# A change to a kernel

A Trainium2 kernel in Tile for eight cores. Each change is traced through the code before it is run; then its result is given, and at the end why.

## The inputs

From the reference program:

~~~python
D_MODEL = 1024
BATCH = 1
SEQ = 512
DEPTH = 1
CTX_LEN = 256
GRID_W = 64
N_ATTN_HEADS = 16
QK_NOPE_DIM = 64
QK_ROPE_DIM = 32
V_HEAD_DIM = 64
Q_LORA_RANK = 384
KV_LORA_RANK = 256
ROPE_THETA = 10000.0
Q_BLOCK = 128
ATTN_SCALE = (QK_NOPE_DIM + QK_ROPE_DIM) ** -0.5
N_SSD_HEADS = 16
SSD_HEAD_DIM = 64
SSD_GROUPS = 2
HEADS_PER_GROUP = N_SSD_HEADS // SSD_GROUPS
SSD_STATE = 128
SSD_CONV = 5
SSD_CHUNK = 128
D_INNER = N_SSD_HEADS * SSD_HEAD_DIM
GN = SSD_GROUPS * SSD_STATE
XBC_WIDTH = D_INNER + 2 * GN
ATTN_WIDTH = N_ATTN_HEADS * V_HEAD_DIM
MIX_WIDTH = ATTN_WIDTH + D_INNER
D_FF = 2816
FFN_CONV = 3
N_MOD = 6
EPS = 1e-6
IN_SPLITS = (Q_LORA_RANK, KV_LORA_RANK, QK_ROPE_DIM, D_INNER, XBC_WIDTH, 2 * N_SSD_HEADS)
IN_WIDTH = sum(IN_SPLITS)
IN_OFFSETS = tuple(int(o) for o in np.cumsum(IN_SPLITS)[:-1])
kernel_name = "hybrid_mla_ssd_diffusion_layer"
~~~

The reference program's inputs, by name, type and shape, before any split over the cores:

~~~text
x: bfloat16 [1, 512, 1024]
c: bfloat16 [1, 1024]
ctx: bfloat16 [1, 256, 1024]
c_ctx: bfloat16 [1024]
w_mod: bfloat16 [1, 1024, 6144]
b_mod: bfloat16 [1, 6144]
mix_pre_norm: bfloat16 [1, 1024]
mix_post_norm: bfloat16 [1, 1024]
w_in: bfloat16 [1, 1024, 3264]
q_norm: bfloat16 [1, 384]
w_q_up: bfloat16 [1, 384, 1536]
kv_norm: bfloat16 [1, 256]
w_kv_up: bfloat16 [1, 256, 2048]
ssd_conv_w: bfloat16 [1, 5, 1536]
ssd_conv_b: bfloat16 [1, 1536]
ssd_a_log: bfloat16 [1, 2, 16]
ssd_dt_bias: bfloat16 [1, 2, 16]
ssd_d: bfloat16 [1, 16]
ssd_norm: bfloat16 [1, 1024]
w_out: bfloat16 [1, 2048, 1024]
ffn_pre_norm: bfloat16 [1, 1024]
ffn_post_norm: bfloat16 [1, 1024]
w_up: bfloat16 [1, 1024, 5632]
ffn_conv_w: bfloat16 [1, 3, 2816]
ffn_conv_b: bfloat16 [1, 2816]
w_down: bfloat16 [1, 2816, 1024]
~~~

## The kernel

This version passes the check below. Parts that the changes do not touch are left out, as marked.

~~~python
from contextlib import ExitStack
import ml_dtypes
import numpy as np
import concourse.bass as bass
from concourse import mybir
BF = mybir.dt.bfloat16
F32 = mybir.dt.float32
AF = mybir.ActivationFunctionType
ALU = mybir.AluOpType
AXX = mybir.AxisListType.X
GROUPS = [list(range(8))]
AX = ("core_a", "core_b", "hbm")
EPS = 1e-6
ATTN_SCALE = 96 ** -0.5
SET_LNEXP = "natural_log_exp_and_others"
SET_SILU = "silu_and_others"
SET_GELU = "gelu_and_others"
def input_shard_spec():
    return {
        "c": (None, AX),
        "c_ctx": (AX,),
        "w_mod": (None, AX, None),
    }
PERM = {"woS", "woA", "wu", "xr", "cst", "ones", "eps", "one1", "st", "va", "vb", "junk", "m25", "gcol", "s1", "Gb0", "Gb1", "dgF",
        "pair", "gpad", "fcw", "fcb", "snv", "ssdG", "ssdW", "atG"}
SHARE = {"PT0": "g0", "PT1": "g1", "xt0": "g0", "xt1": "g1", "sqk": "sq", "sqq": "sq"}
C_I, C_TRF, C_TRB, C_SLF, C_SLB, C_MNF, C_MNB, C_NI, C_PAIR, C_NTF, C_NTB = [128 * i for i in range(11)]
C_N = 128 * 11
def _const_pack():
    i = np.arange(128)
    r, c = i[:, None], i[None, :]
    m = np.zeros((128, C_N), np.float32)
    m[:, C_I:C_I + 128] = r == c
# ... lines 34 to 44 left out
def _rope_pack():
    t = np.arange(512)
    row, col = (t // 64).astype(np.float32), (t % 64).astype(np.float32)
    inv = (10000.0 ** (-np.arange(0, 16, 2, dtype=np.float32) / 16)).astype(np.float32)
    ar, ac = row[:, None] * inv, col[:, None] * inv
    ang = np.concatenate([ar, ar, ac, ac], -1).T
    m = np.zeros((128, 1024), np.float32)
    m[0:64, 0:512] = 1.0
    m[64:96, 0:512] = np.cos(ang)
    m[96:128, 0:512] = np.sin(ang)
    m[64:96, 512:1024] = np.sin(ang)
    return m.astype(ml_dtypes.bfloat16)
def _sel_pack():
    m = np.zeros((8, 32, 4), np.float32)
    for r in range(8):
        for d in range(2):
            for g in range(2):
                m[r, d * 16 + g * 8 + r, d * 2 + g] = 1.0
    return m
def kernel(tc, ins, outs):
    nc = tc.nc
    out = outs[0]
    V, S, P, T, SP = nc.vector, nc.scalar, nc.gpsimd, nc.tensor, nc.sync
    es = ExitStack()
    with es:
# ... lines 70 to 74 left out
        def tl(name, shape, dt=BF):
            if name in SHARE:
                return cur[0].tile(shape, dt, name=name, tag=SHARE[name])
            return (sb if name in PERM else cur[0]).tile(shape, dt, name=name)
        def pt1(name, dt=F32):
            return ps1.tile([128, 512] if dt == F32 else [128, 1024], dt, name=name, tag="p1")
        def pt2(name, dt=F32):
            return ps2.tile([128, 1024] if dt == F32 else [128, 2048], dt, name=name, tag="p2")
        es.enter_context(tc.manual_schedule(engines={mybir.EngineType.Activation, mybir.EngineType.DVE, mybir.EngineType.PE, mybir.EngineType.Pool, mybir.EngineType.SP}))
        S.preload_act_table_set(SET_LNEXP)
        SZ = [128, 128, 96]
        wm0 = tl("wm0", [128, 2048])
        hM = tl("hM", [128, 8, 512])
        hC = tl("hC", [128, 8, 256])
        wA = tl("wA", [128, 8, 128])
        wB = tl("wB", [128, 8, 128])
        wX = tl("wX", [128, 8, 128])
        wZ = tl("wZ", [128, 8, 128])
        preBC = tl("preBC", [128, 776])
        preX = tl("preX", [128, 776])
        dgX = tl("dgX", [128, 5, 128])
        dgB = tl("dgB", [128, 5, 32])
        ckvS = tl("ckvS", [32, 768])
        cqS = tl("cqS", [48, 512])
        sB = tl("sB", [128, 768])
        sC = tl("sC", [128, 512])
        krt = tl("krt", [128, 2, 512])
        dtS = tl("dtS", [128, 768], F32)
        m01g = tl("m01g", [128, 8, 32], F32)
        m01s = tl("m01s", [128, 32], F32)
        wm1 = tl("wm1", [128, 4096])
        xts = [tl(f"xt{i}", [128, 3, 1024]) for i in range(2)]
        def xt(t):
            return xts[t // 3][:, t % 3, :]
        cT = tl("cT", [128, 2])
        cst = tl("cst", [128, C_N])
        va_rows = tl("va_rows", [56, 128])
        vb_rows = tl("vb_rows", [37, 128])
        ctab = nc.inline_tensor(_const_pack(), name="ctab")
        SP.dma_start(out=cT[:, 0:1], in_=ins["c"].rearrange("o k -> k o"))
        SP.dma_start(out=cT[:, 1:2], in_=ins["c_ctx"].rearrange("(k o) -> k o", o=1))
        SP.dma_start(out=va_rows[0:48, :], in_=ins["b_mod"][0].rearrange("(a b) -> a b", b=128))
        SP.dma_start(out=va_rows[48:56, :], in_=ins["mix_pre_norm"][0].rearrange("(a b) -> a b", b=128))
        SP.dma_start(out=wm0[:], in_=ins["w_mod"][0, :, 0:2048])
        SP.dma_start(out=xt(0), in_=ins["x"][0, 0:128, :])
        SP.dma_start(out=cst[:, 0:128], in_=ctab[:, 0:128])
        SP.dma_start(out=xt(1), in_=ins["x"][0, 128:256, :])
        for t in (2, 3):
            SP.dma_start(out=xt(t), in_=ins["x"][0, 128 * t:128 * t + 128, :])
        for t in (4, 5):
            SP.dma_start(out=xt(t), in_=ins["ctx"][0, 128 * t - 512:128 * t - 384, :])
        pid = SP.partition_id()
        wi = ins["w_in"][0].rearrange("(k p) c -> p k c", p=128)
        SP.dma_start(out=wA[:, :, 64:96], in_=wi[:, :, 640:672])
        SP.dma_start(out=wA[:, :, 0:32], in_=wi[:, :, bass.ds(pid * 32 + 384, 32)])
        SP.dma_start(out=wA[:, :, 32:64], in_=wi[:, :, bass.ds(pid * 32 + 2720, 32)])
        SP.dma_start(out=wA[:, :, 96:128], in_=wi[:, :, 3232:3264])
        SP.dma_start(out=wB[:, :, 0:48], in_=wi[:, :, bass.ds(pid * 48, 48)])
        SP.dma_start(out=wB[:, :, 96:128], in_=wi[:, :, bass.ds(pid * 32 + 2976, 32)])
        for g in range(2):
            SP.dma_start(out=wX[:, :, 64 * g:64 * g + 64], in_=wi[:, :, bass.ds(pid * 64 + 1696 + 512 * g, 64)])
        rope = tl("rope", [128, 1024])
        rtab = nc.inline_tensor(_rope_pack(), name="rtab")
        SP.dma_start(out=rope[:], in_=rtab[:, :])
        for g in range(2):
            SP.dma_start(out=wZ[:, :, 64 * g:64 * g + 64], in_=wi[:, :, bass.ds(pid * 64 + 672 + 512 * g, 64)])
        wkv_raw = tl("wkv_raw", [128, 2, 256])
        wkvv = ins["w_kv_up"][0].rearrange("(r j p) c -> r j p c", r=8, j=2)
        for j in range(2):
            SP.dma_start(out=wkv_raw[:, j, :], in_=wkvv[:, j, :, bass.ds(pid * 256, 256)])
        wq_raw = tl("wq_raw", [128, 3, 192])
        wqv = ins["w_q_up"][0].rearrange("(r j p) c -> r j p c", r=8, j=3)
        for j in range(3):
            SP.dma_start(out=wq_raw[:, j, :], in_=wqv[:, j, :, bass.ds(pid * 192, 192)])
        SP.dma_start(out=cst[:, 128:C_N], in_=ctab[:, 128:C_N])
        woS = tl("woS", [128, 8, 1024])
        woA = tl("woA", [128, 8, 1024])
        wu = tl("wu", [128, 8, 704])
        ident = cst[:, C_I:C_I + 128]
        ones = tl("ones", [128, 512])
        eps = tl("eps", [128, 1], F32)
        one1 = tl("one1", [128, 1], F32)
        gpad = tl("gpad", [128, 3, 514])
        vx = tl("vx", [128, 6, 2, 128])
        kT = [tl(f"kT{h}", [97, 768]) for h in range(2)]
        qT = [tl(f"qT{h}", [97, 512]) for h in range(2)]
        V.memset(ones[:], 1.0)
        V.memset(eps[:], EPS)
        V.memset(one1[:], 1.0)
        def warm(n, w=512):
            pdum = pt1("pdum")
            for i in range(n):
                T.matmul(pdum[:, 0:w], lhsT=ones[:, 0:128], rhs=ones[:, 0:w], start=True, stop=True)
        warm(11)
        junk = tl("junk", [128, 1024])
        junkV = tl("junkV", [128, 1024])
        st = tl("st", [128, 16], F32)
        rs = tl("rs", [128, 32], F32)
        ce = tl("ce", [128, 2], F32)
        cs = tl("cs", [128, 2])
        cw5 = tl("cw5", [6, 192])
        hvr = tl("hvr", [1, 12])
        sel = tl("sel", [128, 4], F32)
        ppid = P.partition_id()
        pA = pt2("pA")
        block1 = tc.collective(replica_groups=GROUPS, shared_outs=[m01g[:]], sems=1)
        cc = block1.__enter__()
        S.activation(out=ce[:], in_=cT[:], func=AF.Exp, scale=-1.0)
        V.tensor_scalar(out=ce[:], in0=ce[:], scalar1=1.0, scalar2=None, op0=ALU.add)
        V.reciprocal(ce[:], ce[:])
        V.tensor_tensor(cs[:], ce[:], cT[:], op=ALU.mult)
        pm = pt1("pm")
        for j in range(16):
            T.matmul(pm[:, 2 * j:2 * j + 2], lhsT=wm0[:, 128 * j:128 * j + 128], rhs=cs[:], start=True, stop=True)
        T.matmul(pm[:, 64:120], lhsT=va_rows[:], rhs=ident[0:56, 0:56], start=True, stop=True)
        va = tl("va", [128, 56], F32)
        vb = tl("vb", [128, 37], F32)
        bm, n_mixpre = va[:, 0:48], va[:, 48:56]
        n_ffnpre, n_mixpost, n_ffnpost, qnv, snv = (vb[:, a:a + n] for a, n in ((0, 8), (8, 8), (16, 8), (24, 5), (29, 8)))
        S.activation(out=junk[:], in_=xt(0), func=AF.Square, accum_out=rs[:, 0:1])
        V.tensor_copy(m01s[:], pm[:, 0:32])
        V.tensor_copy(va[:], pm[:, 64:120])
        inc = cc.remote_dma_broadcast_einops(m01g[:], m01s[:], remote_sem=cc.sems[0], repeat="R p f -> S p R f")
        cc.wait_inc(cc.sems[0], inc, acquire=[m01g[:]])
        scw, scb = ins["ssd_conv_w"][0], ins["ssd_conv_b"]
        for a, w, m, o in ((128, 32, 32, 1024), (160, 32, 32, 1280), (0, 64, 64, 0), (64, 64, 64, 512)):
            P.dma_start(out=cw5[0:5, a:a + w], in_=scw[:, bass.ds(ppid * m + o, w)])
            P.dma_start(out=cw5[5:6, a:a + w], in_=scb[0:1, bass.ds(ppid * m + o, w)])
        P.memset(wB[:, :, 48:64], 0.0)
        for t0 in (0, 16):
            P.tensor_scalar(out=wB[:, :, 64 + t0:72 + t0], in0=wA[:, :, 72 + t0:80 + t0], scalar1=-1.0, scalar2=None, op0=ALU.mult)
            P.tensor_copy(wB[:, :, 72 + t0:80 + t0], wA[:, :, 64 + t0:72 + t0])
        block1.__exit__(None, None, None)
        ckvG = tl("ckvG", [128, 2, 768])
        cqG = tl("cqG", [128, 3, 512])
        BG = tl("BG", [128, 2, 768])
        CG = tl("CG", [128, 2, 512])
# ... lines 212 to 215 left out
        P.dma_start(out=sel[96:128, :], in_=seltab[bass.ds(ppid, 1), :, :].rearrange("o a b -> (o a) b"))
        dtb = ins["ssd_dt_bias"][0].rearrange("d (g r) -> r d g", g=2)
        alg = ins["ssd_a_log"][0].rearrange("d (g r) -> r d g", g=2)
        dsk = ins["ssd_d"].rearrange("o (g r) -> r o g", g=2)
        with nc.allow_non_contiguous_dma(reason="small"):
            P.dma_start(out=hvr[:, 0:4].rearrange("p (o d g) -> p o d g", o=1, g=2), in_=dtb[bass.ds(ppid, 1), :, :].unsqueeze(0))
            P.dma_start(out=hvr[:, 4:8].rearrange("p (o d g) -> p o d g", o=1, g=2), in_=alg[bass.ds(ppid, 1), :, :].unsqueeze(0))
            P.dma_start(out=hvr[:, 8:10], in_=dsk[bass.ds(ppid, 1), 0, :])
        for n, k in enumerate(("ffn_pre_norm", "mix_post_norm", "ffn_post_norm")):
            P.dma_start(out=vb_rows[8 * n:8 * n + 8, :], in_=ins[k][0].rearrange("(a b) -> a b", b=128))
        P.dma_start(out=vb_rows[24:27, :].rearrange("j (r p) -> j r p", r=8), in_=ins["q_norm"][0].rearrange("(r j p) -> j r p", r=8, j=3))
        P.dma_start(out=vb_rows[27:29, :].rearrange("j (r p) -> j r p", r=8), in_=ins["kv_norm"][0].rearrange("(r j p) -> j r p", r=8, j=2))
        P.dma_start(out=vb_rows[29:37, :].rearrange("r (g p) -> r g p", g=2), in_=ins["ssd_norm"][0].rearrange("(g r p) -> r g p", g=2, r=8))
        for h in range(2):
            P.memset(kT[h][96:97, :], 1.0)
        P.memset(vx[:], 1.0)
        for t in (preBC, preX):
            for a, b in ((0, 2), (514, 518), (774, 776)):
                P.memset(t[:, a:b], 0.0)
        P.memset(gpad[:, :, 0:1], 0.0)
        P.memset(gpad[:, :, 513:514], 0.0)
        xb = [pt1(f"xb{i}", BF) for i in range(4)]
        xk = [xb[k // 2][:, 512 * (k % 2):512 * (k % 2) + 512] for k in range(8)]
        KO = [0, 2, 1, 3, 4, 6, 5, 7]
        pC = pt2("pC", BF)
        ck = [pC[:, 256 * k:256 * k + 256] for k in range(8)]
        def sq_split(t):
            a = 18 + 2 * t
            S.activation(out=junk[:, 0:512], in_=xt(t)[:, 0:512], func=AF.Square, accum_out=rs[:, a:a + 1])
            V.tensor_tensor_reduce(out=junkV[:, 0:512], in0=xt(t)[:, 512:1024], in1=xt(t)[:, 512:1024], scale=1.0, scalar=0.0,
                                   op0=ALU.mult, op1=ALU.add, accum_out=rs[:, a + 1:a + 2])
            V.tensor_tensor(rs[:, t:t + 1], rs[:, a:a + 1], rs[:, a + 1:a + 2], op=ALU.add)
        def rstd(t, n=1):
            S.activation(out=rs[:, 6 + t:6 + t + n], in_=rs[:, t:t + n], func=AF.Ln, scale=1.0 / 1024, bias=eps[:])
            S.activation(out=rs[:, 12 + t:12 + t + n], in_=rs[:, 6 + t:6 + t + n], func=AF.Exp, scale=-0.5)
            for e in range(t, t + n):
                V.tensor_scalar(out=xt(e), in0=xt(e), scalar1=rs[:, 12 + e:13 + e], scalar2=None, op0=ALU.mult)
        def xtr(e):
            for k in range(8):
                dst = xk[k][:, 128 * e:128 * e + 128] if e < 4 else ck[k][:, 128 * e - 512:128 * e - 384]
                T.transpose(dst, xt(e)[:, 128 * k:128 * k + 128], ident)
        def warm_A(n):
            for i in range(n):
                T.matmul(pA[:, 0:512], lhsT=ones[:, 0:128], rhs=ones[:], start=True, stop=True)
        warm_A(4)
        rstd(0)
        xtr(0)
        warm_A(4)
        sq_split(1)
        sq_split(2)
        rstd(1)
        xtr(1)
        warm_A(3)
        sq_split(3)
        rstd(2)
        xtr(2)
        warm_A(3)
        rstd(3)
        xtr(3)
        sq_split(4)
        sq_split(5)
        rstd(4, 2)
        warm_A(4)
        xtr(4)
        xtr(5)
        warm_A(4)
        m01 = tl("m01", [128, 16, 2], F32)
        sc = tl("sc", [128, 8, 2], F32)
        V.tensor_reduce(m01[:].rearrange("p a b -> p (a b)"), m01g[:].rearrange("p r j -> p j r"), axis=AXX, op=ALU.add)
        V.tensor_tensor(m01[:], m01[:], bm[:, 0:16].unsqueeze(2).to_broadcast([128, 16, 2]), op=ALU.add)
        V.scalar_tensor_tensor(out=sc[:], in0=m01[:, 8:16, :], scalar=1.0, in1=n_mixpre.unsqueeze(2).to_broadcast([128, 8, 2]),
                               op0=ALU.add, op1=ALU.mult)
        def modul(eng, o, i, k, e):
            if eng is S:
                S.activation(out=o, in_=i, func=AF.Identity, scale=sc[:, k, e:e + 1], bias=m01[:, k, e:e + 1])
            else:
                V.tensor_scalar(out=o, in0=i, scalar1=sc[:, k, e:e + 1], scalar2=m01[:, k, e:e + 1], op0=ALU.mult, op1=ALU.add)
        pB = None
        for n, k in enumerate(KO):
            modul((S, V)[n % 2], hM[:, k, :], xk[k], k, 0)
        for k in range(8):
            modul((S, V)[k // 4], hC[:, k, :], ck[k], k, 1)
        pB = pt1("pB")
        pcw = pt1("pcw")
        T.matmul(pcw[:, 0:6], lhsT=cw5[:, 0:128], rhs=ident[0:6, 0:6], start=True, stop=True)
        for q, a in ((32, 128), (64, 128), (96, 160)):
            T.matmul(pcw[q:q + 32, 8:14], lhsT=cw5[:, a:a + 32], rhs=ident[0:6, 0:6], start=True, stop=True)
        T.matmul(pcw[:, 16:26], lhsT=ones[0:1, 0:128], rhs=hvr[:, 0:10], start=True, stop=True)
        T.matmul(pcw[:, 32:69], lhsT=vb_rows[:], rhs=ident[0:37, 0:37], start=True, stop=True)
        for n, k in enumerate(KO):
            T.matmul(pA[:, 0:512], lhsT=wA[:, k, :], rhs=hM[:, k, :], start=(n == 0), stop=(n == 7))
            T.matmul(pB[:], lhsT=wB[:, k, :], rhs=hM[:, k, :], start=(n == 0), stop=(n == 7))
        cwX = tl("cwX", [128, 6], F32)
        cwB = tl("cwB", [128, 6], F32)
        hv = tl("hv", [128, 3, 4], F32)
        V.tensor_copy(cwX[:], pcw[:, 0:6])
        for q, n in ((32, 32), (64, 64)):
            V.tensor_copy(cwB[q:q + n, :], pcw[q:q + n, 8:14])
        V.tensor_copy(hv[:].rearrange("p a b -> p (a b)")[:, 0:10], pcw[:, 16:26])
        V.tensor_copy(vb[:], pcw[:, 32:69])
        for k in range(8):
            T.matmul(pA[:, 512:768], lhsT=wA[:, k, :], rhs=hC[:, k, :], start=(k == 0), stop=(k == 7))
        S.activation(out=preBC[96:128, 2:514], in_=pB[96:128, :], func=AF.Copy)
        S.activation(out=cqS[:], in_=pB[0:48, :], func=AF.Copy)
        V.tensor_copy(preBC[32:64, 2:514], pA[32:64, 0:512])
        for q in (32, 96):
            P.tensor_tensor(dgB[q:q + 32, :, :], ident[q:q + 32, q:q + 32].unsqueeze(1).to_broadcast([32, 5, 32]),
                            cwB[q:q + 32, 0:5].unsqueeze(2).to_broadcast([32, 5, 32]), op=ALU.mult)
        P.tensor_tensor(dgX[:], ident.unsqueeze(1).to_broadcast([128, 5, 128]), cwX[:, 0:5].unsqueeze(2).to_broadcast([128, 5, 128]), op=ALU.mult)
        pX = pt2("pX")
        for k in range(8):
            T.matmul(pX[:, 512:768], lhsT=wX[:, k, :], rhs=hC[:, k, :], start=(k == 0), stop=(k == 7))
        V.tensor_copy(preBC[32:64, 518:774], pA[32:64, 512:768])
        V.tensor_copy(ckvS[:], pA[0:32, 0:768])
        S.preload_act_table_set(SET_SILU)
        pcBC = pt1("pcBC")
        for k in range(5):
            T.matmul(pcBC[32:64, :], lhsT=dgB[32:64, k, :], rhs=preBC[32:64, k:k + 512], start=(k == 0), stop=(k == 4))
            T.matmul(pcBC[96:128, :], lhsT=dgB[96:128, k, :], rhs=preBC[96:128, k:k + 512], start=(k == 0), stop=(k == 4))
        for k in range(5):
            T.matmul(pcBC[64:96, 0:256], lhsT=dgB[32:64, k, :], rhs=preBC[32:64, 516 + k:772 + k], start=(k == 0), stop=(k == 4))
        for k in range(8):
            T.matmul(pX[:, 0:512], lhsT=wX[:, k, :], rhs=hM[:, k, :], start=(k == 0), stop=(k == 7))
        S.activation(out=sB[32:64, 0:512], in_=pcBC[32:64, :], func=AF.Silu, bias=cwB[32:64, 5:6])
        S.activation(out=sC[96:128, :], in_=pcBC[96:128, :], func=AF.Silu, bias=cwB[96:128, 5:6])
        S.activation(out=sB[32:64, 512:768], in_=pcBC[64:96, 0:256], func=AF.Silu, bias=cwB[64:96, 5:6])
        V.tensor_tensor(krt[64:96, 1, :], pB[64:96, :], rope[64:96, 512:1024], op=ALU.mult)
        V.tensor_copy(preX[:, 2:514], pX[:, 0:512])
        V.tensor_copy(preX[:, 518:774], pX[:, 512:768])
        V.tensor_tensor(krt[64:96, 0, :], pA[64:96, 0:512], rope[64:96, 0:512], op=ALU.mult)
        V.tensor_copy(kT[0][64:96, 512:768], pA[64:96, 512:768])
        pZ = pt1("pZ")
        for k in range(8):
            T.matmul(pZ[:], lhsT=wZ[:, k, :], rhs=hM[:, k, :], start=(k == 0), stop=(k == 7))
        TOK = [512, 640, 0, 128, 256, 384]
        pxc = pt2("pxc")
        for k in range(5):
            T.matmul(pxc[:, 0:512], lhsT=dgX[:, k, :], rhs=preX[:, k:k + 512], start=(k == 0), stop=(k == 4))
            T.matmul(pxc[:, 512:768], lhsT=dgX[:, k, :], rhs=preX[:, 516 + k:772 + k], start=(k == 0), stop=(k == 4))
        TOK = [512, 640, 0, 128, 256, 384]
        xsF = tl("xsF", [128, 768])
        sz = tl("sz", [128, 512])
        S.activation(out=sz[:], in_=pZ[:], func=AF.Silu)
        S.activation(out=xsF[:], in_=pxc[:, 0:768], func=AF.Silu, bias=cwX[:, 5:6])
        S.preload_act_table_set(SET_LNEXP)
        S.activation(out=dtS[96:128, :], in_=pA[96:128, 0:768], func=AF.Copy)
        xs = tl("xs", [128, 6, 128])
        u = tl("u", [128, 6, 4], F32)
        na = tl("na", [128, 6, 4], F32)
        dt = tl("dt", [128, 6, 4], F32)
        aB = tl("aB", [128, 6, 4])
        eA = tl("eA", [128, 4], F32)
        dec = tl("dec", [128, 36], F32)
        dtd = tl("dtd", [128, 2, 6, 2], F32)
        dtot = dec[:, 24:36].rearrange("p (c d) -> p c d", d=2)
        xd = [tl(f"xd{d}", [128, 4, 2, 64]) for d in range(2)]
        xdd = [tl(f"xdd{d}", [128, 6, 2, 64]) for d in range(2)]
        xsv = xs[:].rearrange("p c (g e) -> p c g e", g=2)
        dI = tl("dI", [128, 2, 128])
        for n, (dst, src, j) in enumerate(((cqG, cqS[:], 3), (ckvG, ckvS[:], 2), (BG, sB[32:64, :], 2), (CG, sC[96:128, :], 2))):
            inc = cc.remote_dma_broadcast_einops(dst[:], src, remote_sem=cc.sems[n], repeat="R (j p) f -> S (R p) j f", sizes={"j": j})
            cc.wait_inc(cc.sems[n], inc, acquire=[dst[:]])
        P.tensor_tensor(kT[0][64:96, 0:512], krt[64:96, 0, :], krt[64:96, 1, :], op=ALU.add)
        P.tensor_copy(kT[1][64:96, :], kT[0][64:96, :])
        for q in range(2):
            P.dma_start(out=wm1[:, 2048 * q:2048 * q + 2048], in_=ins["w_mod"][0, :, 2048 + 2048 * q:4096 + 2048 * q])
        for g in range(2):
            P.dma_start(out=woS[64 * g:64 * g + 64, :, :],
                        in_=ins["w_out"][0, 1024 + 512 * g:1536 + 512 * g, :].rearrange("(r p) c -> p r c", p=64))
        for h in range(2):
            P.dma_start(out=woA[:, 4 * h:4 * h + 4, :],
                        in_=ins["w_out"][0, 512 * h:512 * h + 512, :].rearrange("(r p) c -> p r c", p=128))
        xr = tl("xr", [128, 512])
        for h in range(2):
            P.dma_start(out=xr[64 * h:64 * h + 64, :], in_=ins["x"][0, bass.ds(ppid * 64, 64), 512 * h:512 * h + 512])
        wq = tl("wq", [128, 3, 2, 128])
        wqr = wq_raw[:].rearrange("p j (h c) -> p j h c", h=2)
        nqn = tl("nqn", [128, 5], F32)
        wkv = tl("wkv", [128, 2, 2, 128])
        for j in range(2):
            V.tensor_scalar(out=wkv[:, j, :, :].rearrange("p e (h c) -> p e h c", h=2),
                            in0=wkv_raw[:, j, :].rearrange("p (h e c) -> p e h c", h=2, e=2), scalar1=qnv[:, 3 + j:4 + j], scalar2=None, op0=ALU.mult)
        V.tensor_scalar(out=nqn[:], in0=qnv, scalar1=-1.0, scalar2=None, op0=ALU.mult)
        for j in range(3):
            V.tensor_scalar(out=wq[:, j, :, 0:96], in0=wqr[:, j, :, :], scalar1=qnv[:, j:j + 1], scalar2=None, op0=ALU.mult)
            rin = wqr[:, j, :, 64:96].rearrange("p h (t s e) -> p h t s e", t=2, s=2)
            rout = wq[:, j, :, 96:128].rearrange("p h (t s e) -> p h t s e", t=2, s=2)
            V.tensor_scalar(out=rout[:, :, :, 0, :], in0=rin[:, :, :, 1, :], scalar1=nqn[:, j:j + 1], scalar2=None, op0=ALU.mult)
            V.tensor_scalar(out=rout[:, :, :, 1, :], in0=rin[:, :, :, 0, :], scalar1=qnv[:, j:j + 1], scalar2=None, op0=ALU.mult)
        sqk = tl("sqk", [128, 2, 768])
        V.tensor_tensor(sqk[:], ckvG[:], ckvG[:], op=ALU.mult)
        sqq = tl("sqq", [128, 3, 512])
        V.tensor_tensor(sqq[:], cqG[:], cqG[:], op=ALU.mult)
        pk2 = pt2("pk2")
        for j in range(2):
            T.matmul(pk2[:, 0:512], lhsT=ones[:, 0:128], rhs=sqk[:, j, 0:512], start=(j == 0), stop=(j == 1))
            T.matmul(pk2[:, 512:768], lhsT=ones[:, 0:128], rhs=sqk[:, j, 512:768], start=(j == 0), stop=(j == 1))
        pxt = pt1("pxt", BF)
        for c in range(6):
            T.transpose(pxt[:, 128 * c:128 * c + 128], xsF[:, TOK[c]:TOK[c] + 128], ident)
        pq2 = pt1("pq2")
        for j in range(3):
            T.matmul(pq2[:], lhsT=ones[:, 0:128], rhs=sqq[:, j, :], start=(j == 0), stop=(j == 2))
        pd = pt1("pd")
        for c in range(6):
            T.matmul(pd[:, 4 * c:4 * c + 4], lhsT=dtS[96:128, TOK[c]:TOK[c] + 128], rhs=sel[96:128, :], start=True, stop=True)
        rk32 = tl("rk32", [128, 768], F32)
        rk = tl("rk", [128, 768])
        S.activation(out=rk32[:], in_=pk2[:, 0:768], func=AF.Ln, scale=1.0 / 256, bias=eps[:])
        S.activation(out=rk[:], in_=rk32[:], func=AF.Exp, scale=-0.5)
        V.tensor_tensor(u[:], pd[:, 0:24].rearrange("p (c q) -> p c q", q=4), hv[:, 0:1, :].to_broadcast([128, 6, 4]), op=ALU.add)
        V.scalar_tensor_tensor(out=na[:], in0=u[:], scalar=-1.0, in1=u[:], op0=ALU.mult, op1=ALU.min)
        S.activation(out=eA[:], in_=hv[:, 1, :], func=AF.Exp)
        S.activation(out=na[:], in_=na[:], func=AF.Exp)
        S.activation(out=na[:], in_=na[:], func=AF.Ln, bias=one1[:])
        V.tensor_copy(xs[:].rearrange("p c d -> p (c d)"), pxt[:, 0:768])
        V.scalar_tensor_tensor(out=dt[:], in0=u[:], scalar=0.0, in1=na[:], op0=ALU.max, op1=ALU.add)
        V.scalar_tensor_tensor(out=aB[:], in0=dt[:], scalar=-1.0, in1=eA[:].unsqueeze(1).to_broadcast([128, 6, 4]), op0=ALU.mult, op1=ALU.mult)
        rq32 = tl("rq32", [128, 512], F32)
        rq = tl("rq", [128, 512])
        S.activation(out=rq32[:], in_=pq2[:], func=AF.Ln, scale=1.0 / 384, bias=eps[:])
        S.activation(out=rq[:], in_=rq32[:], func=AF.Exp, scale=-0.5)
        ckn = tl("ckn", [128, 2, 768])
        V.tensor_tensor(ckn[:], ckvG[:], rk[:].unsqueeze(1).to_broadcast([128, 2, 768]), op=ALU.mult)
        qtab = tl("qtab", [128, 512])
        V.tensor_tensor(qtab[:], rq[:], rope[:, 0:512], op=ALU.mult)
        pdc = pt1("pdc")
        aF, aBk = aB[:, :, 0:2], aB[:, :, 2:4]
        T.matmul(pdc[:, 0:12], lhsT=cst[:, C_SLF:C_SLF + 128], rhs=aF, start=True, stop=True)
        T.matmul(pdc[:, 12:24], lhsT=cst[:, C_SLB:C_SLB + 128], rhs=aBk, start=True, stop=True)
        aV = aB[:].rearrange("p c (d g) -> p c d g", g=2)
        for g in range(2):
            T.matmul(pdc[64 * g:64 * g + 64, 24:36], lhsT=ones[:, 0:64], rhs=aV[:, :, :, g], start=True, stop=True)
        BTk = tl("BTk", [128, 6, 2, 128])
        pbt = pt2("pbt", BF)
        for c in range(6):
            for j in range(2):
                n = 2 * c + j
                T.transpose(pbt[:, 128 * n:128 * n + 128], BG[:, j, TOK[c]:TOK[c] + 128], ident)
        BTf = BTk[:].rearrange("p c j n -> p (c j n)")
        S.activation(out=BTf[:], in_=pbt[:, 0:1536], func=AF.Copy)
        S.activation(out=dec[:], in_=pdc[:, 0:36], func=AF.Exp)
        for d in range(2):
            V.tensor_tensor(dtd[:, d, :, :], dec[:, 12 * d:12 * d + 12].rearrange("p (c g) -> p c g", g=2), dt[:, :, 2 * d:2 * d + 2], op=ALU.mult)
        W = [[tl(f"W{d}{g}", [128, 512]) for g in range(2)] for d in range(2)]
        E = [tl(f"E{d}", [128, 512]) for d in range(2)]
        TR, NT, MN = (C_TRF, C_TRB), (C_NTF, C_NTB), (C_MNF, C_MNB)
        def seg_mm(d, g):
            tr, nt, mn = (cst[:, q[d]:q[d] + 128] for q in (TR, NT, MN))
            pw = pt1("pw")
            T.matmul(pw[:], lhsT=ident, rhs=mn.unsqueeze(1).to_broadcast([128, 4, 128]), start=True, stop=False)
            for c in range(4):
                q = 2 * d + g
                acol = aB[:, 2 + c, q:q + 1]
                o = pw[:, 128 * c:128 * c + 128]
                T.matmul(o, lhsT=acol.to_broadcast([128, 128]), rhs=tr, start=False, stop=False)
                T.matmul(o, lhsT=nt, rhs=acol.to_broadcast([128, 128]), start=False, stop=(c == 3))
            return pw
        def cum_mm(d):
            pe = pt1("pe")
            tr = cst[:, TR[d]:TR[d] + 128]
            for c in range(4):
                for g in range(2):
                    T.matmul(pe[64 * g:64 * g + 64, 128 * c:128 * c + 128], lhsT=aB[:, 2 + c, 2 * d + g:2 * d + g + 1].to_broadcast([128, 64]),
                             rhs=tr, start=True, stop=True)
            return pe
        def exp_to(dst, src):
            S.activation(out=dst[:], in_=src[:], func=AF.Exp)
        pk = pt2("pk")
        for j in range(2):
            T.matmul(pk[:, 0:512], lhsT=wkv[:, j, 0, :], rhs=ckn[:, j, 0:512], start=(j == 0), stop=(j == 1))
            T.matmul(pk[:, 512:768], lhsT=wkv[:, j, 0, :], rhs=ckn[:, j, 512:768], start=(j == 0), stop=(j == 1))
        S.activation(out=kT[0][0:64, :], in_=pk[0:64, 0:768], func=AF.Copy)
        qt2 = tl("qt2", [128, 2, 512])
        def queries(h):
            pq = pt1("pq")
            for j in range(3):
                T.matmul(pq[:], lhsT=wq[:, j, h, :], rhs=cqG[:, j, :], start=(j == 0), stop=(j == 2))
            V.tensor_tensor(qT[h][0:96, :], pq[0:96, :], qtab[0:96, :], op=ALU.mult)
            V.tensor_tensor(qt2[64:96, h, :], pq[96:128, :], qtab[96:128, :], op=ALU.mult)
            V.tensor_tensor(qT[h][64:96, :], qT[h][64:96, :], qt2[64:96, h, :], op=ALU.add)
        def mk_xdd(eng, d):
            eng.tensor_tensor(xdd[d][:], xsv, dtd[:, d, :, :].unsqueeze(3).to_broadcast([128, 6, 2, 64]), op=ALU.mult)
        for d in range(2):
            P.tensor_tensor(xd[d][:], xsv[:, 2:6], dt[:, 2:6, 2 * d:2 * d + 2].unsqueeze(3).to_broadcast([128, 4, 2, 64]), op=ALU.mult)
# ... lines 501 to 503 left out
        def score_max(h, qt):
            pss = pt2("pss")
            T.matmul(pss[:, 0:512], lhsT=qT[h][0:96, 128 * qt:128 * qt + 128], rhs=kT[h][0:96, 0:512], start=True, stop=True)
            T.matmul(pss[:, 512:768], lhsT=qT[h][0:96, 128 * qt:128 * qt + 128], rhs=kT[h][0:96, 512:768], start=True, stop=True)
            V.reduce_max(mx[:, h, qt:qt + 1], pss[:, 0:768], axis=AXX)
        def negm(h):
            pmr = pt1("pmr")
            for qt in range(4):
                T.matmul(pmr[96:97, 128 * qt:128 * qt + 128], lhsT=mx[:, h, qt:qt + 1], rhs=cst[:, C_NI:C_NI + 128], start=True, stop=True)
            S.activation(out=qT[h][96:97, :], in_=pmr[96:97, :], func=AF.Copy)
        queries(0)
        pv = pt2("pv")
        for c in range(6):
            for j in range(2):
# ... lines 518 to 520 left out
        def cbs(g):
            pcb = pt1("pcb")
            gs = slice(64 * g, 64 * g + 64)
            for c in range(4):
                for j in range(2):
                    T.matmul(pcb[:, 128 * c:128 * c + 128], lhsT=BG[gs, j, 128 * c:128 * c + 128], rhs=CG[gs, j, 128 * c:128 * c + 128],
                             start=(j == 0), stop=(j == 1))
            S.activation(out=cb[g][:], in_=pcb[:], func=AF.Copy)
        exp_to(E[0], cum_mm(0))
        S.activation(out=vx[:, :, 0, 0:64], in_=pvv[:, :, 0, :], func=AF.Copy)
        S.activation(out=vx[:, :, 1, 64:128], in_=pvv[:, :, 1, :], func=AF.Copy)
        score_max(0, 0)
        score_max(0, 1)
        S.activation(out=kT[1][0:64, :], in_=pk[64:128, 0:768], func=AF.Copy)
        exp_to(W[0][0], seg_mm(0, 0))
        cbs(0)
# ... lines 537 to 540 left out
        CE = [tl(f"CE{d}", [128, 2, 512]) for d in range(2)]
        def mk_ce(eng, d):
            eng.tensor_tensor(CE[d][:], CG[:], E[d][:].unsqueeze(1).to_broadcast([128, 2, 512]), op=ALU.mult)
        mk_ce(P, 0)
        for g in range(2):
            P.tensor_tensor(W[0][g][:], W[0][g][:], cb[g][:], op=ALU.mult)
        for g in range(2):
            P.tensor_scalar(out=dI[:, g, :], in0=ident, scalar1=hv[:, 2, g:g + 1], scalar2=None, op0=ALU.mult)
        queries(1)
        negm(0)
# ... lines 551 to 554 left out
        for j in range(32):
            T.matmul(pm2[:, j:j + 1], lhsT=wm1[:, 128 * j:128 * j + 128], rhs=cs[:, 0:1], start=True, stop=True)
        V.tensor_copy(m25s[:], pm2[:, 0:32])
        inc = cc.remote_dma_broadcast_einops(m25g[:], m25s[:], remote_sem=cc.sems[4], repeat="R p f -> S p R f")
        cc.wait_inc(cc.sems[4], inc, acquire=[m25g[:]])
        block2.__exit__(None, None, None)
        wuv = ins["w_up"][0].rearrange("(k p) c -> p k c", p=128)
        for h in range(2):
            P.dma_start(out=wu[:, :, 352 * h:352 * h + 352], in_=wuv[:, :, bass.ds(ppid * 352 + 2816 * h, 352)])
        fcw = tl("fcw", [128, 3, 3])
        fcb = tl("fcb", [128, 3])
        fw = ins["ffn_conv_w"][0].rearrange("k c -> c k")
        fb = ins["ffn_conv_b"][0].rearrange("(c o) -> c o", o=1)
        with nc.allow_non_contiguous_dma(reason="small"):
            for i in range(3):
                SP.dma_start(out=fcw[0:SZ[i], i, :], in_=fw[bass.ds(pid * 352 + 128 * i, SZ[i]), :])
                SP.dma_start(out=fcb[0:SZ[i], i:i + 1], in_=fb[bass.ds(pid * 352 + 128 * i, SZ[i]), :])
        PT = [tl(f"PT{h}", [128, 6, 512]) for h in range(2)]
        atS = tl("atS", [128, 512])
        rec = tl("rec", [128, 2, 512], F32)
        def prob1(h, c):
            pst = pt1("pst1")
            T.matmul(pst[:], lhsT=kT[h][:, 128 * c:128 * c + 128], rhs=qT[h][:], start=True, stop=True)
            S.activation(out=PT[h][:, c, :], in_=pst[:], func=AF.Exp, scale=ATTN_SCALE)
        def prob2(h, c2):
            pst = pt2("pst")
            for e in range(2):
                c = 2 * c2 + e
                T.matmul(pst[:, 512 * e:512 * e + 512], lhsT=kT[h][:, 128 * c:128 * c + 128], rhs=qT[h][:], start=True, stop=True)
            S.activation(out=PT[h][:, 2 * c2:2 * c2 + 2, :].rearrange("p a b -> p (a b)"), in_=pst[:], func=AF.Exp, scale=ATTN_SCALE)
        def pv_out(h, po):
            for c in range(6):
                T.matmul(po[:], lhsT=vx[:, c, h, :], rhs=PT[h][:, c, :], start=(c == 0), stop=(c == 5))
        def finish_head(h, po):
            num = slice(64 * h, 64 * h + 64)
            den = slice(64 - 64 * h, 128 - 64 * h)
            S.activation(out=rec[num, 0, :], in_=po[den, :], func=AF.Ln)
            S.activation(out=rec[num, 1, :], in_=rec[num, 0, :], func=AF.Exp, scale=-1.0)
            V.tensor_tensor(atS[num, :], po[num, :], rec[num, 1, :], op=ALU.mult)
        score_max(1, 0)
# ... lines 595 to 605 left out
        H = [tl(f"H{d}", [128, 4, 128], F32) for d in range(2)]
        Hb = [tl(f"Hb{d}", [128, 4, 2, 64]) for d in range(2)]
        h0 = [tl(f"h0{d}", [128, 128], F32) for d in range(2)]
        CL = ([0, 1, 2, 3, 4], [1, 0, 5, 4, 3])
        pS5 = pt1("pS5")
        pS = []
        for d in range(2):
            pSd = pt1("pSd")
            pS.append([pSd[:, 128 * n:128 * n + 128] for n in range(4)] + [pS5[:, 128 * d:128 * d + 128]])
            for n, c in enumerate(CL[d]):
                for j in range(2):
                    for g in range(2):
                        T.matmul(pS[d][n][64 * g:64 * g + 64, 64 * j:64 * j + 64],
                                 lhsT=BTk[:, c, j, 64 * g:64 * g + 64], rhs=xdd[d][:, c, g, :], start=True, stop=True)
        def chain(d):
            V.tensor_copy(h0[d][:], pS[d][0])
            prev = h0[d][:]
            for n in range(1, 5):
                nxt = H[d][:, (n - 1 if d == 0 else 4 - n), :]
                V.scalar_tensor_tensor(out=nxt, in0=prev, scalar=dtot[:, CL[d][n], d:d + 1], in1=pS[d][n], op0=ALU.mult, op1=ALU.add)
                prev = nxt
            P.tensor_copy(Hb[d][:].rearrange("p c j e -> p (c j e)"), H[d][:].rearrange("p c e -> p (c e)"))
# ... lines 628 to 637 left out
        py = pt1("py")
# ... lines 639 to 668 left out
        V.scalar_tensor_tensor(out=s1[:], in0=m25[:, 16:24], scalar=1.0, in1=n_ffnpre, op0=ALU.add, op1=ALU.mult)
# ... lines 670 to 701 left out
        S.activation(out=st[:, 3:4], in_=pssd[:, 0:1], func=AF.Ln, scale=1.0 / 1024, bias=eps[:])
        S.activation(out=st[:, 4:5], in_=st[:, 3:4], func=AF.Exp, scale=-0.5)
# ... lines 704 to 708 left out
        V.tensor_scalar(out=mS[:], in0=pmS[:], scalar1=st[:, 4:5], scalar2=None, op0=ALU.mult)
# ... lines 710 to 715 left out
        def rms_col(src, c0):
            S.activation(out=junk[:, 0:512], in_=src, func=AF.Square, accum_out=st[:, c0:c0 + 1])
            pp = pt1("pp")
            T.matmul(pp[:, 0:1], lhsT=pair[:], rhs=st[:, c0:c0 + 1], start=True, stop=True)
            S.activation(out=st[:, c0 + 1:c0 + 2], in_=pp[:, 0:1], func=AF.Ln, scale=1.0 / 1024, bias=eps[:])
            S.activation(out=st[:, c0 + 2:c0 + 3], in_=st[:, c0 + 1:c0 + 2], func=AF.Exp, scale=-0.5)
            return st[:, c0 + 2:c0 + 3]
# ... lines 723 to 726 left out
        V.scalar_tensor_tensor(out=x2[:], in0=mxg[:], scalar=r1, in1=xr[:], op0=ALU.mult, op1=ALU.add)
        r2 = rms_col(x2[:], 8)
        x2n = tl("x2n", [128, 512])
        V.tensor_scalar(out=x2n[:], in0=x2[:], scalar1=r2, scalar2=None, op0=ALU.mult)
# ... lines 731 to 736 left out
        def colb(ap):
            return ap.rearrange("p (h j) -> p j h", h=2).unsqueeze(3).to_broadcast([128, 4, 2, 64])
# ... lines 739 to 746 left out
        def up(pt, i, val):
            n = SZ[i]
            o = 352 * val + 128 * i
            for k in range(8):
                T.matmul(pt[0:n, :], lhsT=wu[:, k, o:o + n], rhs=h2v[:, :, k % 4, k // 4, :], start=(k == 0), stop=(k == 7))
# ... lines 752 to 783 left out
        V.scalar_tensor_tensor(out=yb[:], in0=yo[:], scalar=r3, in1=x2[:], op0=ALU.mult, op1=ALU.add)
# ... lines 785 to 788 left out
        for h, eng in ((0, SP), (1, S)):
            eng.dma_start(out=out[0].rearrange("(r t) c -> t r c", t=64)[:, :, 512 * h:512 * h + 512], in_=oG[64 * h:64 * h + 64, :, :])
~~~

## The check

Each version is built for the chip and then run in the instruction-level simulator with its race detector on. The run must end, and the outputs must be finite and agree with the reference within bounds. A version can fail by a data race, a semaphore race, a deadlock, NaN or inf, wrong values, a read of memory that it has not written, or a refusal by the build. The simulator fills memory that was never written with NaN and refuses most reads of bytes that still belong to an earlier tile. Tile gives a tile its slot at its first write; tiles of one tag take their slots in the order in which the code first writes them, while other ready work may be reordered; a deadlock over slots is found when the kernel is built.

## Change 1, to the kernel above

~~~diff
--- before.py
+++ after.py
@@ -115,8 +115,8 @@
         SP.dma_start(out=cT[:, 1:2], in_=ins["c_ctx"].rearrange("(k o) -> k o", o=1))
         SP.dma_start(out=va_rows[0:48, :], in_=ins["b_mod"][0].rearrange("(a b) -> a b", b=128))
         SP.dma_start(out=va_rows[48:56, :], in_=ins["mix_pre_norm"][0].rearrange("(a b) -> a b", b=128))
+        SP.dma_start(out=xt(0), in_=ins["x"][0, 0:128, :])
         SP.dma_start(out=wm0[:], in_=ins["w_mod"][0, :, 0:2048])
-        SP.dma_start(out=xt(0), in_=ins["x"][0, 0:128, :])
         SP.dma_start(out=cst[:, 0:128], in_=ctab[:, 0:128])
         SP.dma_start(out=xt(1), in_=ins["x"][0, 128:256, :])
         for t in (2, 3):
@@ -176,7 +176,7 @@
         hvr = tl("hvr", [1, 12])
         sel = tl("sel", [128, 4], F32)
         ppid = P.partition_id()
-        pA = pt2("pA")
+        pW = pt2("pW")
         block1 = tc.collective(replica_groups=GROUPS, shared_outs=[m01g[:]], sems=1)
         cc = block1.__enter__()
         S.activation(out=ce[:], in_=cT[:], func=AF.Exp, scale=-1.0)
@@ -239,72 +239,78 @@
         KO = [0, 2, 1, 3, 4, 6, 5, 7]
         pC = pt2("pC", BF)
         ck = [pC[:, 256 * k:256 * k + 256] for k in range(8)]
-        def sq_split(t):
-            a = 18 + 2 * t
-            S.activation(out=junk[:, 0:512], in_=xt(t)[:, 0:512], func=AF.Square, accum_out=rs[:, a:a + 1])
-            V.tensor_tensor_reduce(out=junkV[:, 0:512], in0=xt(t)[:, 512:1024], in1=xt(t)[:, 512:1024], scale=1.0, scalar=0.0,
-                                   op0=ALU.mult, op1=ALU.add, accum_out=rs[:, a + 1:a + 2])
-            V.tensor_tensor(rs[:, t:t + 1], rs[:, a:a + 1], rs[:, a + 1:a + 2], op=ALU.add)
+        def sq(eng, t):
+            if eng is S:
+                S.activation(out=junk[:], in_=xt(t), func=AF.Square, accum_out=rs[:, t:t + 1])
+            else:
+                V.tensor_tensor_reduce(out=junkV[:], in0=xt(t), in1=xt(t), scale=1.0, scalar=0.0, op0=ALU.mult, op1=ALU.add,
+                                       accum_out=rs[:, t:t + 1])
         def rstd(t, n=1):
             S.activation(out=rs[:, 6 + t:6 + t + n], in_=rs[:, t:t + n], func=AF.Ln, scale=1.0 / 1024, bias=eps[:])
             S.activation(out=rs[:, 12 + t:12 + t + n], in_=rs[:, 6 + t:6 + t + n], func=AF.Exp, scale=-0.5)
-            for e in range(t, t + n):
-                V.tensor_scalar(out=xt(e), in0=xt(e), scalar1=rs[:, 12 + e:13 + e], scalar2=None, op0=ALU.mult)
+        def xn(e):
+            V.tensor_scalar(out=xt(e), in0=xt(e), scalar1=rs[:, 12 + e:13 + e], scalar2=None, op0=ALU.mult)
         def xtr(e):
             for k in range(8):
                 dst = xk[k][:, 128 * e:128 * e + 128] if e < 4 else ck[k][:, 128 * e - 512:128 * e - 384]
                 T.transpose(dst, xt(e)[:, 128 * k:128 * k + 128], ident)
         def warm_A(n):
             for i in range(n):
-                T.matmul(pA[:, 0:512], lhsT=ones[:, 0:128], rhs=ones[:], start=True, stop=True)
+                T.matmul(pW[:, 0:512], lhsT=ones[:, 0:128], rhs=ones[:], start=True, stop=True)
         warm_A(4)
         rstd(0)
+        xn(0)
         xtr(0)
-        warm_A(4)
-        sq_split(1)
-        sq_split(2)
-        rstd(1)
+        warm_A(8)
+        sq(V, 1)
+        sq(S, 2)
+        rstd(1, 2)
+        sq(V, 3)
+        sq(S, 4)
+        xn(1)
+        xn(2)
         xtr(1)
-        warm_A(3)
-        sq_split(3)
-        rstd(2)
         xtr(2)
-        warm_A(3)
+        warm_A(5)
         rstd(3)
+        xn(3)
         xtr(3)
-        sq_split(4)
-        sq_split(5)
-        rstd(4, 2)
-        warm_A(4)
-        xtr(4)
-        xtr(5)
-        warm_A(4)
         m01 = tl("m01", [128, 16, 2], F32)
         sc = tl("sc", [128, 8, 2], F32)
         V.tensor_reduce(m01[:].rearrange("p a b -> p (a b)"), m01g[:].rearrange("p r j -> p j r"), axis=AXX, op=ALU.add)
         V.tensor_tensor(m01[:], m01[:], bm[:, 0:16].unsqueeze(2).to_broadcast([128, 16, 2]), op=ALU.add)
         V.scalar_tensor_tensor(out=sc[:], in0=m01[:, 8:16, :], scalar=1.0, in1=n_mixpre.unsqueeze(2).to_broadcast([128, 8, 2]),
                                op0=ALU.add, op1=ALU.mult)
+        sq(S, 5)
+        rstd(4, 2)
+        warm_A(3)
         def modul(eng, o, i, k, e):
             if eng is S:
                 S.activation(out=o, in_=i, func=AF.Identity, scale=sc[:, k, e:e + 1], bias=m01[:, k, e:e + 1])
             else:
                 V.tensor_scalar(out=o, in0=i, scalar1=sc[:, k, e:e + 1], scalar2=m01[:, k, e:e + 1], op0=ALU.mult, op1=ALU.add)
-        pB = None
+        ME = (V, S, V, S, V, S, V, S)
         for n, k in enumerate(KO):
-            modul((S, V)[n % 2], hM[:, k, :], xk[k], k, 0)
+            modul(ME[n], hM[:, k, :], xk[k], k, 0)
+            if n == 3:
+                xn(4)
+                xn(5)
         for k in range(8):
-            modul((S, V)[k // 4], hC[:, k, :], ck[k], k, 1)
+            modul((S, V)[k >= 3], hC[:, k, :], ck[k], k, 1)
         pB = pt1("pB")
+        pAx = pt1("pAx")
+        pAc = pt1("pAc")
         pcw = pt1("pcw")
         T.matmul(pcw[:, 0:6], lhsT=cw5[:, 0:128], rhs=ident[0:6, 0:6], start=True, stop=True)
         for q, a in ((32, 128), (64, 128), (96, 160)):
             T.matmul(pcw[q:q + 32, 8:14], lhsT=cw5[:, a:a + 32], rhs=ident[0:6, 0:6], start=True, stop=True)
         T.matmul(pcw[:, 16:26], lhsT=ones[0:1, 0:128], rhs=hvr[:, 0:10], start=True, stop=True)
-        T.matmul(pcw[:, 32:69], lhsT=vb_rows[:], rhs=ident[0:37, 0:37], start=True, stop=True)
         for n, k in enumerate(KO):
-            T.matmul(pA[:, 0:512], lhsT=wA[:, k, :], rhs=hM[:, k, :], start=(n == 0), stop=(n == 7))
+            T.matmul(pAx[:], lhsT=wA[:, k, :], rhs=hM[:, k, :], start=(n == 0), stop=(n == 7))
             T.matmul(pB[:], lhsT=wB[:, k, :], rhs=hM[:, k, :], start=(n == 0), stop=(n == 7))
+            if n == 4:
+                xtr(4)
+                xtr(5)
         cwX = tl("cwX", [128, 6], F32)
         cwB = tl("cwB", [128, 6], F32)
         hv = tl("hv", [128, 3, 4], F32)
@@ -312,12 +318,11 @@
         for q, n in ((32, 32), (64, 64)):
             V.tensor_copy(cwB[q:q + n, :], pcw[q:q + n, 8:14])
         V.tensor_copy(hv[:].rearrange("p a b -> p (a b)")[:, 0:10], pcw[:, 16:26])
-        V.tensor_copy(vb[:], pcw[:, 32:69])
         for k in range(8):
-            T.matmul(pA[:, 512:768], lhsT=wA[:, k, :], rhs=hC[:, k, :], start=(k == 0), stop=(k == 7))
+            T.matmul(pAc[:, 0:256], lhsT=wA[:, k, :], rhs=hC[:, k, :], start=(k == 0), stop=(k == 7))
         S.activation(out=preBC[96:128, 2:514], in_=pB[96:128, :], func=AF.Copy)
         S.activation(out=cqS[:], in_=pB[0:48, :], func=AF.Copy)
-        V.tensor_copy(preBC[32:64, 2:514], pA[32:64, 0:512])
+        V.tensor_copy(preBC[32:64, 2:514], pAx[32:64, :])
         for q in (32, 96):
             P.tensor_tensor(dgB[q:q + 32, :, :], ident[q:q + 32, q:q + 32].unsqueeze(1).to_broadcast([32, 5, 32]),
                             cwB[q:q + 32, 0:5].unsqueeze(2).to_broadcast([32, 5, 32]), op=ALU.mult)
@@ -325,8 +330,11 @@
         pX = pt2("pX")
         for k in range(8):
             T.matmul(pX[:, 512:768], lhsT=wX[:, k, :], rhs=hC[:, k, :], start=(k == 0), stop=(k == 7))
-        V.tensor_copy(preBC[32:64, 518:774], pA[32:64, 512:768])
-        V.tensor_copy(ckvS[:], pA[0:32, 0:768])
+        V.tensor_copy(preBC[32:64, 518:774], pAc[32:64, 0:256])
+        V.tensor_copy(ckvS[:, 0:512], pAx[0:32, :])
+        V.tensor_copy(ckvS[:, 512:768], pAc[0:32, 0:256])
+        S.activation(out=dtS[96:128, 0:512], in_=pAx[96:128, :], func=AF.Copy)
+        S.activation(out=dtS[96:128, 512:768], in_=pAc[96:128, 0:256], func=AF.Copy)
         S.preload_act_table_set(SET_SILU)
         pcBC = pt1("pcBC")
         for k in range(5):
@@ -342,12 +350,15 @@
         V.tensor_tensor(krt[64:96, 1, :], pB[64:96, :], rope[64:96, 512:1024], op=ALU.mult)
         V.tensor_copy(preX[:, 2:514], pX[:, 0:512])
         V.tensor_copy(preX[:, 518:774], pX[:, 512:768])
-        V.tensor_tensor(krt[64:96, 0, :], pA[64:96, 0:512], rope[64:96, 0:512], op=ALU.mult)
-        V.tensor_copy(kT[0][64:96, 512:768], pA[64:96, 512:768])
+        V.tensor_tensor(krt[64:96, 0, :], pAx[64:96, :], rope[64:96, 0:512], op=ALU.mult)
+        V.tensor_copy(kT[0][64:96, 512:768], pAc[64:96, 0:256])
         pZ = pt1("pZ")
         for k in range(8):
             T.matmul(pZ[:], lhsT=wZ[:, k, :], rhs=hM[:, k, :], start=(k == 0), stop=(k == 7))
         TOK = [512, 640, 0, 128, 256, 384]
+        pvb = pt1("pvb")
+        T.matmul(pvb[:, 0:37], lhsT=vb_rows[:], rhs=ident[0:37, 0:37], start=True, stop=True)
+        V.tensor_copy(vb[:], pvb[:, 0:37])
         pxc = pt2("pxc")
         for k in range(5):
             T.matmul(pxc[:, 0:512], lhsT=dgX[:, k, :], rhs=preX[:, k:k + 512], start=(k == 0), stop=(k == 4))
@@ -358,7 +369,6 @@
         S.activation(out=sz[:], in_=pZ[:], func=AF.Silu)
         S.activation(out=xsF[:], in_=pxc[:, 0:768], func=AF.Silu, bias=cwX[:, 5:6])
         S.preload_act_table_set(SET_LNEXP)
-        S.activation(out=dtS[96:128, :], in_=pA[96:128, 0:768], func=AF.Copy)
         xs = tl("xs", [128, 6, 128])
         u = tl("u", [128, 6, 4], F32)
         na = tl("na", [128, 6, 4], F32)
~~~

### Trace

1. Hunks in order.
   - Loads: `xt(0)` is issued before `wm0`.
   - PSUM: `pA` becomes `pW` (tag p2).
   - Norm statistics: `sq_split` becomes `sq(eng, t)`. The scaling leaves `rstd` and becomes `xn(e)`. The warm-up counts change.
   - Order: `xtr(4)` and `xtr(5)` leave the norm section and go into the wA/wB matmul loop at `n == 4`. `xn(4)` and `xn(5)` go into the hM `modul` loop at `n == 3`.
   - Engines: the `modul` split changes.
   - Projections: `pAx` and `pAc` (tag p1, one bank each) replace the two halves of `pA`, and all readers are renamed.
   - `dtS`: its copy is cut in two and moved earlier.
   - `vb`: its transpose leaves `pcw` and goes to a new tile `pvb` (tag p1).

2. Load order. `xt(0)` and `wm0` are different tiles with different sources, and both are written before any reader in the code. The matmuls on `wm0` and the `S.activation` on `xt(0)` come later and get their waits from Tile. This closes.

3. Statistics columns: is each `rs` column written before `rstd` reads it?
   - Column 0 comes from the unchanged Square on `xt(0)`.
   - `sq(V, 1)` and `sq(S, 2)` precede `rstd(1, 2)`, which reads columns 1:3 and writes 7:9 and 13:15.
   - `sq(V, 3)` precedes `rstd(3)`.
   - `sq(S, 4)` and `sq(S, 5)` precede `rstd(4, 2)`, which reads 4:6 and writes 10:12 and 16:18.
   - `rs` has 32 columns, so all fit. `junk` and `junkV` are [128, 1024], the width of `xt(t)`.

4. Scaling: is each row tile scaled before it is transposed? `xn(0)` precedes `xtr(0)`, `xn(1)` and `xn(2)` precede `xtr(1)` and `xtr(2)`, and `xn(3)` precedes `xtr(3)`. `xn(4)` and `xn(5)` run in the `modul` loop after `n == 3`, before the matmul loop that holds `xtr(4)`. `sq(S, 4)` and `sq(S, 5)` read the raw rows before those scalings. The row tiles are in order.

5. The moved context transposes: who writes `ck[k]` before its first reader? `ck = [pC[:, 256 * k:256 * k + 256] ...]` is a view of `pC`. The only printed writes to it are `T.transpose(dst, ...)` in `xtr(e)` for `e >= 4`, at columns `128 * e - 512`, so 0:128 for e=4 and 128:256 for e=5. The order of the code after the change is as follows.
   - The hM loop `modul(ME[n], hM[:, k, :], xk[k], k, 0)`, with `xn(4)` and `xn(5)` at n=3.
   - `for k in range(8): modul((S, V)[k >= 3], hC[:, k, :], ck[k], k, 1)`.
   - Then `pB`, `pAx`, `pAc` and `pcw`, and the matmul loop with `if n == 4: xtr(4); xtr(5)`.

   By hand: at k=0 ScalarE reads `pC[:, 0:256]` into `hC[:, 0, :]`, k=2 is ScalarE's last, and at k=3 VectorE reads `pC[:, 768:1024]`. At k=7 VectorE reads `pC[:, 1792:2048]`. Up to that point `pC` has had no write at all. Before the change, `xtr(4)` and `xtr(5)` stood above this loop; both calls have been removed from there.

6. Can the scheduler put the transposes first? Tile builds its dependencies from the order of accesses in the code. The pair here is a read of `pC` followed by a later write, so the edge holds the transpose behind the read, not the read behind the transpose. PE, DVE and Activation are also named in `manual_schedule`. No printed line adds an edge the other way. The reads therefore come before the data on any schedule that respects the traced edges.

7. Could the bytes hold some valid value? `pC` is a p2 tile, and its slot is given at its first write, which comes after the read. Before `pC`, the only p2 tile is `pW`, which `warm_A` writes. Two outcomes are left: `pC` has no slot or owner when it is read, or its slot is a region of PSUM never written by this tile. Either is a read of memory without a write. The Trainium skill's PSUM page says nothing resets PSUM data between kernels, so hardware would read leftovers; the simulator fills such memory with NaN. If the build let the read through, the values would go through `modul` into `hC`, then through `wA` into `pAc` and `ckvS`, so the read is where the fault is met first.

8. New p1 tiles: do the slots suffice? The pool lines are left out. Four `xb` tiles are live at once in the passing code. `pcw`, `pAx`, `pB` and `pAc`, in order of first write, take the place of those four as the hM moduls finish. `pcBC` can follow `pcw`, whose readers (`cwX`, `cwB`, `hv`) precede it in the code. `pZ` can follow any of the others: the last reads of `pB`, `pAx` and `pAc` (the krt products and the `kT[0][64:96, 512:768]` copy) are all above it. No cycle shows here with four slots.

9. Renamed operands. `pAx` is [128, 512] F32, and its readers take partitions 0:32, 32:64, 64:96 and 96:128 at full width. `pAc` is written at 0:256 and read at 0:256. Each is one 2 KiB bank with one accumulation group at a time, and `start` is set on the first matmul of each, as the PSUM page requires. The two `dtS` pieces cover 0:768.

10. `vb` delay: does anything read it before `pvb`? `n_mixpre` is taken from `va`, not `vb`. The printed readers, such as `qnv` in `wkv` and `wq`, come after `V.tensor_copy(vb[:], pvb[:, 0:37])`. This closes. Whether the omitted lines still name `pA` cannot be seen, and the verdict does not rest on it.

11. Weighing: slots, columns and renames hold in the printed code. The one fault is certain on every schedule: the eight `modul` reads of `ck[k]` stand before the only writes to `pC`. Should the simulator let that read pass, NaN in `hC` would be the next symptom. The forecast is a read of never-written memory.

Verdict before the run: it reads memory that it has not written, or goes out of bounds (chance of passing: 3 in 100).

### Result

The version read memory that it had not written, or went out of bounds.

~~~text
concourse.bass_interp.WorkerFailure: Worker process crashed during simulation: 1 (exit code 1), 2 (exit code 1), 3 (exit code 1), 5 (exit code 1), 6 (exit code 1), 7 (exit code 1), 8 (exit code 1)
Worker 1 raised RuntimeError: Attempt to read data for psum tensor pC_285 (id: 8) accessed memory that's uninitialized
(The other workers' errors are in this exception's `raised`, and on stderr.)
~~~

## Trying a fix

Step 5 found this: worker 1's read of uninitialized PSUM tensor `pC_285` is `modul` taking `ck[k]` before `xtr(4)` and `xtr(5)` write it. The `hC` loop must follow those transposes and precede the `pAc` matmuls; moving it there keeps the later transposes.

~~~diff
--- before.py
+++ after.py
@@ -296,6 +296,4 @@
                 xn(4)
                 xn(5)
-        for k in range(8):
-            modul((S, V)[k >= 3], hC[:, k, :], ck[k], k, 1)
         pB = pt1("pB")
         pAx = pt1("pAx")
@@ -312,4 +310,6 @@
                 xtr(4)
                 xtr(5)
+        for k in range(8):
+            modul((S, V)[k >= 3], hC[:, k, :], ck[k], k, 1)
         cwX = tl("cwX", [128, 6], F32)
         cwB = tl("cwB", [128, 6], F32)
~~~

All sixteen transposes into `pC` now precede its eight readers, and `hC` is complete before its first matmul. TensorE reaches the transposes without needing `hC`, so no wait cycle shows. The `pcw` copies on VectorE now follow the `hC` work, yet `pcBC` is written later still. The slot counts stand in left-out lines, likely four p1 and two p2; a hidden deadlock there is the remaining, small risk. Chance of passing: 92 in 100.

The patched version passed the check.

The run confirms that the early read was the fault and that no second one stops the check; the patched version was not run on a chip. The patch cures the fault and takes back none of the reordering. It sets the `hC` work before the `pcw` copies on VectorE; the place just before the `pAc` matmuls would spare those copies that wait. The try's slot counts rest on left-out lines.

## Why change 1 failed

Tile takes dependencies from the order of the code, so a read listed above the first write gets no wait on that write. In the passing kernel `xtr(4)` and `xtr(5)` stood above both `modul` loops, which protected the `ck` reads.

A chip would be harmed (not run): by the Trainium skill's PSUM page the data would be 0.0 or an earlier kernel's or tile's leftovers, so `hC` would be wrong.

The trace in hindsight. Step 5 decided it, with step 6 giving the direction of the edge; both hold.

Step 7 is false in "hardware would read leftovers" as a general claim: the PSUM page says the first kernel in a fresh process reads 0.0, and that nothing resets the data within a process.

The run settles step 7's open choice: the build accepted the kernel, and the simulator refused the read as uninitialized. Step 8's four p1 slots are the least that the passing kernel can have, since its four `xb` tiles are live at once; the pool lines are left out, and the pass shows that the slots suffice. Steps 8 to 10 named no second fault, and the patched version keeps the code they checked.

To carry over. When a change moves the writes of a tile to a later point, look up every alias of that tile (here `ck` for `pC`) and check that each reader that needs those writes stands below their new place, since Tile orders accesses as the code lists them.
